# A change to a kernel

A Trainium2 kernel in raw Bass. Each change is traced through the code before it is run; then its result is given, and at the end why.

## The inputs

From the reference program:

~~~python
D_MODEL = 1024
BATCH = 1
SEQ = 1024
DEPTH = 1
GRID_W = 64
CTX_LEN = 256
N_MOD = 6
D_MIX = D_MODEL
D_REC = D_MIX // 2
REC_HEADS = 8
REC_HEAD_DIM = D_REC // REC_HEADS
CONV_W = 4
LRU_C = 8.0
D_POOL = D_MIX // 4
POOL_WINDOWS = (2, 4, 8, 16)
POOL_GROUP = D_POOL // len(POOL_WINDOWS)
D_FOUR = D_MIX - D_REC - D_POOL
FOUR_HEADS = 4
FOUR_HEAD_DIM = D_FOUR // FOUR_HEADS
D_IN = 2 * D_REC + D_POOL + D_FOUR
N_GROUPS = 4
EXPERTS_PER_GROUP = 4
N_EXPERTS = N_GROUPS * EXPERTS_PER_GROUP
TOP_K_EXPERT = 2
D_EXPERT = 512
EPS = 1e-6
kernel_name = 'hybrid_rglru_pool_fourier_hmoe_dit'
~~~

The reference program's inputs, by name, type and shape:

~~~text
x: float32 [1, 1024, 1024]
c: float32 [1, 1024]
ctx: float32 [1, 256, 1024]
c_ctx: float32 [1024]
mod_w: float32 [1, 1024, 6144]
mod_b: float32 [1, 6144]
norm_mix_g: float32 [1, 1024]
norm_ffn_g: float32 [1, 1024]
w_in: float32 [1, 1024, 1536]
conv_w: float32 [1, 4, 512]
conv_b: float32 [1, 512]
rec_gate_a_w: float32 [1, 2, 8, 64, 64]
rec_gate_a_b: float32 [1, 2, 512]
rec_gate_x_w: float32 [1, 2, 8, 64, 64]
rec_gate_x_b: float32 [1, 2, 512]
rec_lambda: float32 [1, 2, 512]
pool_w: float32 [1, 4, 64, 64]
pool_scale: float32 [1, 256]
fourier_w: float32 [1, 4, 64, 64]
w_out: float32 [1, 1024, 1024]
router_group_w: float32 [1, 1024, 4]
router_group_b: float32 [1, 4]
router_expert_w: float32 [1, 1024, 16]
router_expert_b: float32 [1, 16]
expert_w_gate: float32 [1, 16, 1024, 512]
expert_w_up: float32 [1, 16, 1024, 512]
expert_w_down: float32 [1, 16, 512, 1024]
final_norm_g: float32 [1024]
~~~

## The kernel

This version passes the check below. Parts that the changes do not touch are left out, as marked.

~~~python
from contextlib import ExitStack
import numpy as np
import concourse.bass as bass
from concourse import mybir
F32 = mybir.dt.float32
F32R = mybir.dt.float32r
BF16 = mybir.dt.bfloat16
I32 = mybir.dt.int32
ALU = mybir.AluOpType
ACT = mybir.ActivationFunctionType
AX = mybir.AxisListType
P = 128
D = 1024
KD = D // P
SEQ = 1024
NT = SEQ // P
CTX = 256
NC_ = CTX // P
ROWS, COLS = 16, 64
D_REC, D_POOL, D_FOUR = 512, 256, 256
D_IN = 2 * D_REC + D_POOL + D_FOUR
NI = D_REC // P
TOT = CTX + SEQ
HALF = 512
GRID_PAD = 8
NE, NG, EPG = 16, 4, 4
DE = 512
KE = DE // P
EPS = 1e-6
GELU_C = float(np.sqrt(2.0 / np.pi))
MAXT = SEQ * 2 // P + NE
TAB = MAXT + 2
NFLD = 5
CO = {}
# ... lines 35 to 40 left out
NCONST = _at
PV = {}
# ... lines 43 to 47 left out
NPV = _at
def constants():
    c = np.zeros((P, NCONST), np.float32)
    def put(name, value):
        c[:, CO[name][0]:CO[name][1]] = value
# ... lines 53 to 81 left out
def build(nc, x, c, ctx, c_ctx, mod_w, mod_b, norm_mix_g, norm_ffn_g, w_in, conv_w, conv_b, gate_a_w, gate_a_b,
          gate_x_w, gate_x_b, lam, pool_w, pool_scale, fourier_w, w_out, rg_w, rg_b, re_w, re_b, wg, wu, wd,
          final_g, consts, dft, out):
    xn_d = nc.dram_tensor("normed_rows", [SEQ, D], F32).ap()
    x1_d = nc.dram_tensor("mixed_rows", [SEQ, D], F32).ap()
    y_d = nc.dram_tensor("expert_rows", [MAXT, P, D], F32).ap()
    es = ExitStack()
    with es:
# ... lines 90 to 92 left out
        def at(name, shape, dt, off):
            size = int(np.prod(shape[1:])) * (2 if dt == BF16 else 4)
            assert base + off + size <= end, (name, base + off + size - end)
            free_at[0] = max(free_at[0], off + size)
            return nc.alloc_sbuf_tensor_at(name, list(shape), dt, offset=base + off)
        cursor = [0]
        def keep(name, shape, dt=F32):
            off = cursor[0]
            size = int(np.prod(shape[1:])) * (2 if dt == BF16 else 4)
            cursor[0] += (size + 31) // 32 * 32
            return at(name, shape, dt, off)
        def sem(name):
            return es.enter_context(nc.semaphore(name))
        bank = [es.enter_context(nc.psum_tensor(f"bank{i}", [P, HALF], F32)) for i in range(8)]
# ... lines 107 to 115 left out
        stat = keep("stat", [P, 64])
        LG = keep("LG", [P, NT, NG + NE])
# ... lines 118 to 121 left out
        PHASE = cursor[0]
        def K(name):
            return cst[:, CO[name][0]:CO[name][1]]
        ident, ones = K("ident"), K("ones")
        def V(name, i=None):
            a, b = PV[name]
            return pv[:, a:b] if i is None else pv[:, a + i:a + i + 1]
# ... lines 129 to 140 left out
        macc = at("macc", [P, D], F32, o); o += 4096
        rec0 = o
        RH = [at(f"RH{d}", [P, TOT], F32, o + 5120 * d) for d in range(2)]
        IH = [at(f"IH{d}", [P, TOT], F32, o + 10240 + 5120 * d) for d in range(2)]
        AA = [at(f"AA{d}", [P, TOT], F32, o + 20480 + 5120 * d) for d in range(2)]
        Q = at("Q", [P, TOT], F32, o + 30720); o += 35840
        U = [at(f"U{d}", [P, TOT], F32, o + 5120 * d) for d in range(2)]; o += 10240
        ZPL = TOT + 6
# ... lines 149 to 161 left out
        wfb = at("wfb", [P, 2, P], F32, o); o += 1024
        csw = at("csw", [P, 2, 256], F32, PHASE + 32768 + 6 * 4096)
        wpb = at("wpb", [P, 2, P], F32, o); o += 1024
        lamw = at("lamw", [P, 6, 2 * NI], F32, o); o += 192
        hb_ = at("hb_", [P, 4, NI], F32, o); o += 64
        NX = 3
# ... lines 168 to 170 left out
        h2 = at("h2", [P, KD, P], F32, rec0 + 28672)
        o = PHASE
        WP = at("WP", [P, KE, 2, 3 * D], F32R, o); o += KE * 2 * 3 * D * 4
        raw = at("raw", [P, KE, 3 * D], F32, o); o += KE * 3 * D * 4
# ... lines 175 to 180 left out
        RK = at("RK", [P, NE, NT], F32, o); o += 512
        rkt = at("rkt", [P, NT], F32, o); o += 32
        RV = at("RV", [P, NE, NT, NFLD], BF16, o); o += 1280
# ... lines 184 to 188 left out
        R_ = {}
# ... lines 190 to 194 left out
            v_ = rs[:, ra:ra + size]
            if n_ == "rem":
                v_ = v_.rearrange("p (e t) -> p e t", t=NT)
            elif len(sh_) == 1:
                v_ = v_.rearrange("p (t a) -> p t a", a=4)
            elif len(sh_) == 2:
                v_ = v_.rearrange("p (t a b) -> p t a b", a=4, b=4)
            R_[n_] = v_
            ra += size
        NF = 4
        fa = [at(f"fa{n}", [P, D], F32, PHASE + 4096 * n) for n in range(NF)]
        fb = [at(f"fb{n}", [P, D], F32, PHASE + 16384 + 4096 * n) for n in range(NF)]
        fj = [at(f"fj{n}", [P, D], F32, PHASE + 32768 + 4096 * n) for n in range(2)]
        fx = at("fx", [P, NT, D], F32, PHASE + 98304)
        gfin = at("gfin", [P, D], F32, PHASE + 98304 + 32768)
        s_cst = sem("consts_in")
        s_prow = sem("param_rows_in")
        s_x = sem("x_in")
        s_rw = sem("router_in")
        s_bd = sem("blockdiag_in")
        s_gb2 = sem("mix_gate_bias_in")
        s_gb5 = sem("ffn_gate_bias_in")
# ... lines 217 to 245 left out
        s_y = sem("recurrent_done")
        s_gp = sem("gelu_poly")
        s_gth = sem("gelu_tanh")
        s_gel = sem("gelu_ready")
# ... lines 250 to 259 left out
        s_macc = sem("mod_summed")
        s_m25 = sem("mod_product")
        s_mrow = sem("mod_ready")
        s_mix = sem("mix_ready")
        s_mixu = sem("mix_taken")
# ... lines 265 to 306 left out
        s_held = sem("pool_held")
        s_end = sem("experts_finished")
        s_zp = sem("conv_pads_zeroed")
        s_tri = sem("bf16_constants")
        s_tpa = sem("h_ready_scalar")
        s_tpv = sem("h_ready_vector")
        s_hgu = sem("gate_up_hi")
        s_hdn = sem("down_hi")
        s_pch = sem("prepare_chain")
        s_fg = [sem(f"expert_rows_in{n}") for n in range(NF)]
        s_gb3 = sem("shift_bias_in")
        s_gb4 = sem("scale_bias_in")
        s_gff = sem("ffn_gain_in")
        s_fl = [sem(f"sums_in{n}") for n in range(NF)]
        s_fx1 = sem("final_sum")
        s_fs = sem("final_square")
        s_fm = sem("final_mean")
        s_fr = sem("final_root")
        s_fo = sem("final_row")
        s_out = [sem(f"out_stored{n}") for n in range(NF)]
        COLT = [("x", 0), ("g", 0), ("p", 0), ("x", 1), ("g", 1), ("p", 1), ("x", 2), ("g", 2), ("x", 3), ("g", 3),
                ("f", 0), ("f", 1)]
        OFF = {"x": 0, "g": D_REC, "p": 2 * D_REC, "f": 2 * D_REC + D_POOL}
        GATES_AFTER = {("p", 0): 0, ("p", 1): 1, ("g", 2): 2, ("g", 3): 3}
        UNITS = [(ct, part) for ct in COLT for part in ((("c",) if ct[0] == "x" else ()) + (0, 1))]
        UNIT = {u: n for n, u in enumerate(UNITS)}
        GPARTS = [(CTX, HALF), (CTX + HALF, HALF), (0, CTX)]
        GUNITS = [(i, d, g, q) for i in range(NI) for d in range(2) for g in range(2) for q in range(3)]
        NMC = 6 * D // 256
        MORD = (0, 1, 2, 5, 3, 4)
        MCH = D // 256
        block = es.enter_context(nc.Block())
        @block.sync
        def _(sp):
# ... lines 341 to 353 left out
            def load_mod(n):
                if 2 <= n < 2 * MCH + 2:
                    sp.wait_ge(s_modu, n - 1)
                if n >= 2 * MCH + 2:
                    sp.wait_ge(s_modv, n - 1 - 2 * MCH)
                a = MORD[n // MCH] * D + n % MCH * 256
                sp.dma_start(mring[:, n % 2], mv[:, :, a:a + 256]).then_inc(s_mod[n % 2], 16)
# ... lines 361 to 368 left out
            def load_win(n):
                if n >= 3:
                    sp.wait_ge(s_z, UNIT[(COLT[n - 3], 1)] + 1)
                a = OFF[COLT[n][0]] + COLT[n][1] * P
                sp.dma_start(wring[:, n % 3], wv[:, :, a:a + P]).then_inc(s_win[n % 3], 16)
# ... lines 374 to 376 left out
            for d in range(2):
                for g, w in enumerate((gate_a_w, gate_x_w)):
                    for h in range(2):
                        sp.dma_start(bdg[64 * h:64 * h + 64, 2 * d + g, :, 64 * h:64 * h + 64],
# ... lines 381 to 434 left out
            def load_gate_up(e, j):
                for g, w in enumerate((wg, wu)):
                    a = w[0, e] if isinstance(e, int) else w[0, e].rearrange("a k n -> (a k) n")
                    sp.dma_start(raw[:, j, g * D:(g + 1) * D].rearrange("p (k n) -> p k n", n=HALF),
                                 a[2 * P * j:2 * P * (j + 1), :].rearrange("(k p) n -> p k n", p=P)).then_inc(s_rgu[j], 16)
            def load_down(e, j):
                a = wd[0, e] if isinstance(e, int) else wd[0, e].rearrange("a h n -> (a h) n")
                sp.dma_start(raw[:, j, 2 * D:], a[j * P:(j + 1) * P, :]).then_inc(s_rdn[j], 16)
# ... lines 443 to 445 left out
            for n in range(2):
                sp.wait_ge(s_xnd[n], 16 * (NT // 2))
            sp.wait_ge(s_mrow, 8)
            for j in range(KE):
                load_gate_up(0, j)
# ... lines 451 to 458 left out
                    load_down(bass.ds(e, 1), j)
            for j in range(KE):
                sp.wait_ge(s_logu[j], NE)
                sp.wait_ge(s_lod[j], NE)
            for h in range(2):
                sp.dma_start(fx[:, 4 * h:4 * h + 4], x1v[:, 4 * h:4 * h + 4]).then_inc(s_fl[h], 16)
            sp.dma_start(gfin[:], final_g.partition_broadcast(P)).then_inc(s_gf, 16)
            ov = out[0].rearrange("(t p) d -> p t d", p=P)
            for t in range(NT):
                n = t % NF
                sp.wait_ge(s_fo, t + 1)
                sp.dma_start(ov[:, t], fb[n][:]).then_inc(s_out[n], 16)
            for n in range(NF):
                sp.wait_ge(s_out[n], 16 * (NT // NF))
        @block.gpsimd
        def _(pool):
            pool.memset(g5[:], 0.0).then_inc(s_zero, 1)
            pool.memset(held[:], 0.0).then_inc(s_held, 1)
            pool.memset(zpad[:], 0.0).then_inc(s_zp, 1)
            pool.memset(bdg[:], 0.0).then_inc(s_bd0, 1)
            pool.memset(wfb[:], 0.0).then_inc(s_bd0, 1)
            pool.memset(wpb[:], 0.0).then_inc(s_bd0, 1)
            pool.wait_ge(s_cst, 16)
            pool.tensor_copy(tri_b[:], K("tri")).then_inc(s_tri, 1)
            pool.tensor_copy(ones_b[:], ones).then_inc(s_tri, 1)
            chain = [0]
            def link(ins):
                chain[0] += 1
                ins.then_inc(s_pc, 1)
                pool.wait_ge(s_pc, chain[0])
            def add(o_, a_, b_):
                return pool.tensor_tensor(o_, a_, b_, ALU.add)
# ... lines 491 to 523 left out
            def hold(n):
                pool.wait_ge(s_held, n + 1)
                pool.tensor_tensor(held[:], held[:], held[:], ALU.mult).then_inc(s_held, 1)
            def split_down(e1, j):
                pool.wait_ge(s_hdn, 4 * e1 + j + 1)
                pool.tensor_tensor(WP[:, j, 1, 2 * D:], raw[:, j, 2 * D:], WP[:, j, 0, 2 * D:].bitcast(F32),
                                   ALU.subtract).then_inc(s_lod[j], 1)
            def gather(q):
                pool.wait_ge(s_ids, q + 1)
                if not isinstance(q, int):
                    hold(q - 2)
                pool.indirect_dma_start(out=xg[:], out_offset=None, in_=xn_d,
                                        in_offset=bass.IndirectOffsetOnAxis(ap=idg[:, 0:1], axis=0)).then_inc(s_xg, 16)
            for n in range(2):
# ... lines 538 to 543 left out
            W = pool.value_load(tab[0:1, 3, 0:1], min_val=NE, max_val=MAXT)
            with pool.Fori(0, MAXT // 2) as it:
                with pool.If(2 * it < W):
                    for par in range(2):
                        s = 2 * it + par
                        L = pool.value_load(tab[0:1, 2, bass.ds(s, 1)], min_val=0, max_val=1)
# ... lines 550 to 554 left out
                                split_down(E1, j)
            Wl = pool.value_load(tab[0:1, 3, 1:2], min_val=NE, max_val=MAXT)
            for n in range(2):
                pool.wait_ge(s_ys[n], 8 * Wl + 16)
            pool.wait_ge(s_xg, 16 * Wl + 32)
            hold(Wl)
            pool.memset(stat[:, 63:64], 0.0).then_inc(s_end, 1)
            y_rows = y_d.rearrange("s p d -> (s p) d")
            for t in range(NT):
                n = t % NF
                if t >= NF:
                    pool.wait_ge(s_out[n], 16 * (t // NF))
                for a, buf in enumerate((fa, fb)):
                    pool.indirect_dma_start(out=buf[n][:], out_offset=None, in_=y_rows,
                                            in_offset=bass.IndirectOffsetOnAxis(ap=pos[:, a, t:t + 1], axis=0))\
                        .then_inc(s_fg[n], 16)
        @block.tensor
        def _(pe):
            pe.wait_ge(s_cst, 16)
            pe.wait_ge(s_prow, 16 * len(PV))
            pe.transpose(bank[7][:, 0:NPV], prow[0:NPV, :], ident[0:NPV, 0:NPV]).then_inc(s_pvp, 1)
            pe.wait_ge(s_silu, 1)
            for n in range(2 * MCH):
                pe.wait_ge(s_mod[n % 2], 16 * (n // 2 + 1))
                for h in range(2):
# ... lines 580 to 600 left out
            for m in range(2):
                for q, name in enumerate(("cos64", "sin64")):
                    mm = pe.matmul(bank[7][:, (2 * m + q) * P:(2 * m + q + 1) * P], K(name), wfb[:, m, :],
                                   start=True, stop=True)
            mm.then_inc(s_csw, 1)
            pe.wait_ge(s_tpa, 12)
            pe.wait_ge(s_tpv, 12)
            def z_tile(n):
                ct = COLT[n]
                pe.wait_ge(s_win[n % 3], 16 * (n // 3 + 1))
                for part in ((("c",) if ct[0] == "x" else ()) + (0, 1)):
                    u = UNIT[(ct, part)]
                    if u >= 4:
                        pe.wait_ge(s_zu, u - 3)
                    o_ = bank[u % 4][:, 0:CTX] if part == "c" else bank[u % 4][:]
                    for k in range(KD):
                        src = hTc[:, k, :] if part == "c" else hT[:, k, part * HALF:(part + 1) * HALF]
                        mm = pe.matmul(o_, wring[:, n % 3, k, :], src, start=k == 0, stop=k == KD - 1)
                    mm.then_inc(s_z, 1)
                    last = mm
                return last
            def gates(i):
                pe.wait_ge(s_conv, i + 1)
                for d in range(2):
                    for g in range(2):
                        for q, (a, w) in enumerate(GPARTS):
                            n = GUNITS.index((i, d, g, q))
                            if n >= 3:
                                pe.wait_ge(s_gu, n - 2)
                            pe.matmul(bank[4 + n % 3][:, 0:w], bdg[:, 2 * d + g, i, :], U[i % 2][:, a:a + w],
                                      start=True, stop=True).then_inc(s_g, 1)
            def mod_product(m):
                i = MORD.index(m) - 2
                pe.wait_ge(s_macc, i + 1)
                for h in range(2):
                    if i + h:
                        pe.wait_ge(s_mrow, 2 * i + h)
                    pe.matmul(bank[7][:], ones, macc[:, h * HALF:(h + 1) * HALF], start=True,
                              stop=True).then_inc(s_m25, 1)
            MOD_AFTER = {5: 2, 7: 5, 9: 3, 11: 4}
            pe.wait_ge(s_cswc, 1)
            for n, ct in enumerate(COLT):
                z_tile(n)
                if ct in GATES_AFTER:
                    gates(GATES_AFTER[ct])
                if n in MOD_AFTER:
                    mod_product(MOD_AFTER[n])
            NU = len(UNITS)
            pe.wait_ge(s_zu, NU)
            pe.wait_ge(s_pd, 2)
            for i in range(NT):
                u = NU + i
                pe.wait_ge(s_zu, u - 3)
                for m, zf in enumerate((zf0, zf1)):
                    mm = pe.matmul(bank[u % 4][:, m * 256:(m + 1) * 256], zf[:, i * P:(i + 1) * P], csw[:, m, :],
                                   start=True, stop=True)
                mm.then_inc(s_z, 1)
            pe.wait_ge(s_mrow, 8)
            pe.wait_ge(s_gu, len(GUNITS))
            for m in range(2):
                for h in range(2):
                    q = 2 * m + h
                    if q >= 2:
                        pe.wait_ge(s_py, q - 1)
                    pe.matmul(bank[6 + q % 2][:], wpb[:, m, :], yT[:, 4 + m, h * HALF:(h + 1) * HALF], start=True,
                              stop=True).then_inc(s_pm, 1)
            pe.wait_ge(s_zu, NU + NT)
            for k in range(NT):
# ... lines 669 to 679 left out
            def out_proj(t):
                for h in range(2):
                    u = 2 * t + h
                    if u >= 4:
                        pe.wait_ge(s_mixu, u - 3)
                    for k in range(KD):
                        mm = pe.matmul(bank[u % 4][:], yT[:, k, t * P:(t + 1) * P],
                                       wout_sb[:, k, h * HALF:(h + 1) * HALF], start=k == 0, stop=k == KD - 1)
                    mm.then_inc(s_mix, 1)
            def turn(t):
                pe.wait_ge(s_xn, t + 1)
                if t >= 1:
                    pe.wait_ge(s_h2, t)
                for k in range(KD):
                    mm = pe.transpose(bank[4 + k // 4][:, (k % 4) * P:(k % 4 + 1) * P], xs[t % 2][:, k * P:(k + 1) * P],
                                      ident)
                mm.then_inc(s_t2, 1)
            def logits(t):
                pe.wait_ge(s_h2, t + 1)
                if t >= 1:
                    pe.wait_ge(s_lg, t)
                for k in range(KD):
                    mm = pe.matmul(bank[6][:, 0:NG + NE], h2[:, k, :], rw[:, k, :], start=k == 0, stop=k == KD - 1)
                mm.then_inc(s_lgp, 1)
# ... lines 704 to 721 left out
            def slot_numbers(q, E1, first=False):
                pe.wait_ge(s_oh, q + 1)
                if not first or q:
                    pe.wait_ge(s_idf, q)
                for i in range(NT):
                    mm = pe.matmul(bank[2][:, 0:NFLD], oh[:, i, :],
                                   RV[:, E1, i, :] if isinstance(E1, int) else
                                   RV[:, bass.ds(E1, 1), i, :].rearrange("p a n -> p (a n)"),
                                   start=i == 0, stop=i == NT - 1)
                mm.then_inc(s_idx, 1)
            def turn_rows(q, r):
                if r == 0:
                    pe.wait_ge(s_xg, 16 * q + 16)
                for k in range(4):
                    kk = 4 * r + k
                    mm = pe.transpose(bank[(3, 6)[r]][:, k * P:(k + 1) * P], xg[:, kk * P:(kk + 1) * P], ident)
                mm.then_inc(s_xgt, 1)
# ... lines 739 to 752 left out
            def turn_hidden(s, h):
                pe.wait_ge(s_hid, 2 * s + h + 1)
                for j in range(2 * h, 2 * h + 2):
                    mm = pe.transpose(bank[(7, 0)[h]][:, j * P:(j + 1) * P], sg[:, j * P:(j + 1) * P], ident)
                mm.then_inc(s_hT, 1)
# ... lines 758 to 772 left out
            W = pe.value_load(tab[0:1, 3, 0:1], min_val=NE, max_val=MAXT)
# ... lines 774 to 776 left out
            with pe.Fori(0, MAXT // 2) as it:
                with pe.If(2 * it < W):
                    for par in range(2):
                        s = 2 * it + par
                        E = pe.value_load(tab[0:1, 0, bass.ds(s, 1)], min_val=0, max_val=NE - 1)
# ... lines 782 to 795 left out
        def _(act):
            A_ = act.activation
# ... lines 798 to 802 left out
            for t in range(NT + NC_):
                src = ctxt[:, t] if t < NC_ else xt[:, t - NC_]
                if t >= 2:
                    act.wait_ge(s_ss, t - 1)
                A_(AA[t % 2][:, 0:D], src, ACT.Square, accum_out=stat[:, t:t + 1]).then_inc(s_ss, 1)
            act.wait_ge(s_ms, 1)
            A_(stat[:, 0:10], stat[:, 0:10], ACT.Sqrt).then_inc(s_sq, 1)
            def h_unit(n):
                part = n // KD
                k = n % KD
                g = 1 if part == 0 else 0
                dst = hTc[:, k, :] if part == 0 else hT[:, k, (part - 1) * HALF:part * HALF]
                return k, g, dst, bank[n % 4][:, 0:CTX if part == 0 else HALF]
# ... lines 816 to 838 left out
            def take_g(i):
                if i >= 2:
                    act.wait_ge(s_y, i - 1)
                if i >= 1:
                    act.wait_ge(s_gel, i)
                for part in (0, 1):
                    u = UNIT[(("g", i), part)]
                    act.wait_ge(s_z, u + 1)
                    A_(gz[i % 2][:, part * HALF:(part + 1) * HALF], bank[u % 4][:], ACT.Copy)
                    A_(gt[:, part * HALF:(part + 1) * HALF], bank[u % 4][:], ACT.Square).then_inc(s_zu, 1)
            def gelu_tanh(i):
                act.wait_ge(s_gp, i + 1)
                A_(gt[:], gt[:], ACT.Tanh, scale=GELU_C).then_inc(s_gth, 1)
            def take_p(m):
                for part in (0, 1):
                    u = UNIT[(("p", m), part)]
                    act.wait_ge(s_z, u + 1)
                    A_(yT[:, 4 + m, part * HALF:(part + 1) * HALF], bank[u % 4][:], ACT.Copy).then_inc(s_zu, 1)
            def take_f(m):
                if m == 0:
                    act.wait_ge(s_m25, 8)
                else:
                    act.wait_ge(s_conv, NI)
                for part in (0, 1):
                    u = UNIT[(("f", m), part)]
                    act.wait_ge(s_z, u + 1)
                    A_((zf0, zf1)[m][:, part * HALF:(part + 1) * HALF], bank[u % 4][:], ACT.Copy).then_inc(s_zu, 1)
# ... lines 866 to 882 left out
            def rec_root(i):
                for d in range(2):
                    act.wait_ge(s_rm, 2 * i + d + 1)
                    A_(RH[d][:], RH[d][:], ACT.Sqrt, scale=0.25).then_inc(s_rr, 1)
# ... lines 887 to 910 left out
            NU = len(UNITS)
# ... lines 912 to 922 left out
            for t in range(NT):
                act.wait_ge(s_x1, t + 1)
                A_(xm[t % 2][:], xr[t % NX][:], ACT.Square, accum_out=stat[:, 10 + t:11 + t]).then_inc(s_ss2, 1)
                act.wait_ge(s_ms2, t + 1)
                A_(stat[:, 18 + t:19 + t], stat[:, 10 + t:11 + t], ACT.Sqrt).then_inc(s_rt2, 1)
                act.wait_ge(s_t2, t + 1)
                if t >= 1:
# ... lines 930 to 937 left out
            def hi_gate_up(e1, j):
                act.wait_ge(s_rgu[j], 32 * e1 + 32)
                A_(WP[:, j, 0, 0:2 * D], raw[:, j, 0:2 * D], ACT.Copy).then_inc(s_hgu, 1)
            def hi_down(e1, j):
                act.wait_ge(s_rdn[j], 16 * e1 + 16)
                A_(WP[:, j, 0, 2 * D:], raw[:, j, 2 * D:], ACT.Copy).then_inc(s_hdn, 1)
            def hi_rows(q, p2, r):
                act.wait_ge(s_xgt, 2 * q + r + 1)
                A_(xp[:, p2, 0, 4 * r:4 * r + 4, :], bank[(3, 6)[r]][:].rearrange("p (k n) -> p k n", n=P),
                   ACT.Copy).then_inc(s_xgh, 1)
# ... lines 948 to 956 left out
            W = act.value_load(tab[0:1, 3, 0:1], min_val=NE, max_val=MAXT)
            with act.Fori(0, MAXT // 2) as it:
                with act.If(2 * it < W):
                    for par in range(2):
                        s = 2 * it + par
                        L = act.value_load(tab[0:1, 2, bass.ds(s, 1)], min_val=0, max_val=1)
# ... lines 963 to 985 left out
            for t in range(NT):
                act.wait_ge(s_fx1, t + 1)
                if t >= 2:
                    act.wait_ge(s_fs, t - 1)
                A_(fj[t % 2][:], fx[:, t], ACT.Square, accum_out=stat[:, 28 + t:29 + t]).then_inc(s_fs, 1)
                act.wait_ge(s_fm, t + 1)
                A_(stat[:, 36 + t:37 + t], stat[:, 28 + t:29 + t], ACT.Sqrt).then_inc(s_fr, 1)
        @block.vector
        def _(dve):
            chain = [0]
            def link(ins):
                chain[0] += 1
                ins.then_inc(s_dv, 1)
                dve.wait_ge(s_dv, chain[0])
# ... lines 1000 to 1004 left out
            link(tt(lamw[:, 0], lamw[:, 2], lamv, ALU.max))
            ts(lamw[:, 2], lamw[:, 2], 0.0, None, ALU.max).then_inc(s_lam, 1)
            for d in range(2):
                ts(hb_[:, 2 * d], V("ba")[:, d * NI:(d + 1) * NI], 0.5, None, ALU.mult)
                ts(hb_[:, 2 * d + 1], V("bx")[:, d * NI:(d + 1) * NI], 0.5, None, ALU.mult)
            link(dve.memset(stat[:], 0.0))
            dve.memset(stat[:, 62:63], 0.0).then_inc(s_pv, 1)
            dve.wait_ge(s_sil, 1)
            sc_ = silu_c[:].rearrange("p a k -> p (a k)")
            link(stt(out=sc_, in0=sc_, scalar=1.0, in1=pv[:, 0:2 * KD], op0=ALU.add, op1=ALU.mult))
            ts(sc_, sc_, 0.5, None, ALU.mult).then_inc(s_silu, 1)
            dve.wait_ge(s_lame, 1)
            e_, s2_, p_, s_ = lamw[:, 1], lamw[:, 3], lamw[:, 4], lamw[:, 5]
# ... lines 1018 to 1027 left out
            ts(s_, p_, -4.0, None, ALU.mult)
            ts(p_, p_, 4.0, None, ALU.mult).then_inc(s_lamc, 1)
            dve.wait_ge(s_ss, NT + NC_)
            ts(stat[:, 0:10], stat[:, 0:10], 1.0 / D, EPS, ALU.mult, ALU.add).then_inc(s_ms, 1)
            dve.wait_ge(s_sq, 1)
            link(dve.reciprocal(stat[:, 0:10], stat[:, 0:10]))
            for t in range(NT + NC_):
                src = ctxt[:, t] if t < NC_ else xt[:, t - NC_]
                ts(src, src, stat[:, t:t + 1], None, ALU.mult).then_inc(s_xs, 1)
            dve.wait_ge(s_modu, 2 * MCH)
            m01 = bank[6][:, 0:4 * KD].rearrange("p (j g) -> p j g", g=2)
# ... lines 1039 to 1044 left out
            for n in range(1, 3 * KD, 2):
# ... lines 1046 to 1049 left out
                ts(dst, bank[n % 4][:, 0:CTX if part == 0 else HALF], sc_mix[:, k, g:g + 1], sh_mix[:, k, g:g + 1],
                   ALU.mult, ALU.add).then_inc(s_tpv, 1)
            def conv(i):
                dve.wait_ge(s_zu, UNIT[(("x", i), 1)] + 1)
                for a, b, w in ((0, 0, CTX), (CTX, CTX + 3, SEQ)):
                    u = U[i % 2][:, a:a + w]
                    for tap in (0, 1, 3):
                        ins = stt(out=u, in0=zpad[:, b + tap:b + tap + w], scalar=V("convw", tap * NI + i), in1=u,
                                  op0=ALU.mult, op1=ALU.add)
                        if tap != 3:
                            link(ins)
                ins.then_inc(s_conv, 1)
            def gelu_poly(i):
                dve.wait_ge(s_zu, UNIT[(("g", i), 1)] + 1)
                link(ts(gt[:], gt[:], 0.044715, 1.0, ALU.mult, ALU.add))
                tt(gt[:], gt[:], gz[i % 2][:], ALU.mult).then_inc(s_gp, 1)
            def gelu_end(i):
                dve.wait_ge(s_gth, i + 1)
                stt(out=gz[i % 2][:], in0=gt[:], scalar=1.0, in1=gz[i % 2][:], op0=ALU.add,
                    op1=ALU.mult).then_inc(s_gel, 1)
            def rec_input(i):
                for d in range(2):
                    dve.wait_ge(s_ra, 2 * i + d + 1)
                    stt(out=IH[d][:], in0=IH[d][:], scalar=1.0, in1=U[i % 2][:], op0=ALU.add, op1=ALU.mult)
                    if d:
                        dve.wait_ge(s_rm, 2 * i + 1)
                    link(tt(Q[:], AA[d][:], AA[d][:], ALU.mult))
                    stt(out=RH[d][:], in0=Q[:], scalar=1.0, in1=RH[d][:], op0=ALU.add, op1=ALU.mult).then_inc(s_rm, 1)
            def rec_scan(i):
                for d in range(2):
                    dve.wait_ge(s_rr, 2 * i + d + 1)
                    link(tt(IH[d][:], IH[d][:], RH[d][:], ALU.mult))
                    if d == 0:
                        link(dve.tensor_tensor_scan(RH[0][:], AA[0][:], IH[0][:], 0.0, ALU.mult, ALU.add))
                    else:
                        r = lambda b_, lo, hi: b_[:, lo:hi][:, ::-1]
                        link(dve.tensor_tensor_scan(r(RH[1], 0, CTX), r(AA[1], 0, CTX), r(IH[1], 0, CTX), 0.0,
                                                    ALU.mult, ALU.add))
                        link(dve.tensor_tensor_scan(r(RH[1], CTX, TOT), r(AA[1], CTX, TOT), r(IH[1], CTX, TOT),
                                                    RH[1][:, 0:1], ALU.mult, ALU.add))
                link(tt(RH[0][:, CTX:], RH[0][:, CTX:], RH[1][:, CTX:], ALU.add))
                stt(out=yT[:, i, :], in0=gz[i % 2][:], scalar=0.5, in1=RH[0][:, CTX:], op0=ALU.mult,
                    op1=ALU.mult).then_inc(s_y, 1)
            def mod_sums(m):
                for q in range(MCH):
                    n = MORD.index(m) * MCH + q
                    dve.wait_ge(s_mod[n % 2], 16 * (n // 2 + 1))
                    dst = macc[:, q * 256:(q + 1) * 256]
                    for k in range(KD):
                        ck = silu_c[:, 0, k:k + 1]
                        if k == 0:
                            link(ts(dst, mring[:, n % 2, k, :], ck, None, ALU.mult))
                        else:
                            ins = stt(out=dst, in0=mring[:, n % 2, k, :], scalar=ck, in1=dst, op0=ALU.mult,
                                      op1=ALU.add)
                            if k < KD - 1:
                                link(ins)
                    ins.then_inc(s_modv, 1)
                    dve.wait_ge(s_modv, n + 1 - 2 * MCH)
                dve.memset(stat[:, 62:63], 0.0).then_inc(s_macc, 1)
            def mod_end(m):
                i = MORD.index(m) - 2
                g = {2: g2, 5: g5, 3: shr, 4: scr}[m]
                dve.wait_ge({2: s_gb2, 5: s_gb5, 3: s_gb3, 4: s_gb4}[m], 16)
                for h in range(2):
                    dve.wait_ge(s_m25, 2 * i + h + 1)
                    tt(g[:, h * HALF:(h + 1) * HALF], g[:, h * HALF:(h + 1) * HALF], bank[7][:],
                       ALU.add).then_inc(s_mrow, 1)
                if m == 4:
                    dve.wait_ge(s_mrow, 8)
                    dve.wait_ge(s_gff, 16)
                    link(stt(out=scr[:], in0=scr[:], scalar=1.0, in1=gff[:], op0=ALU.add, op1=ALU.mult))
            conv(0)
            gelu_poly(0)
            mod_sums(2)
            gelu_end(0)
            rec_input(0)
            conv(1)
            rec_scan(0)
            gelu_poly(1)
            mod_end(2)
            mod_sums(5)
            gelu_end(1)
            rec_input(1)
            conv(2)
            rec_scan(1)
            gelu_poly(2)
            mod_end(5)
            mod_sums(3)
            gelu_end(2)
            rec_input(2)
            conv(3)
            rec_scan(2)
            gelu_poly(3)
            mod_end(3)
            mod_sums(4)
            gelu_end(3)
            rec_input(3)
            rec_scan(3)
            mod_end(4)
            for m in range(2):
                dve.wait_ge(s_fc, m + 1)
                cs = (gt, Q)[m]
                tt(yT[:, 6 + m, 0:HALF], cs[:, 0:HALF], bank[2 + m][:], ALU.add)
                tt(yT[:, 6 + m, HALF + 1:SEQ][:, ::-1], cs[:, 1:HALF], bank[2 + m][:, 1:HALF], ALU.subtract)
                dve.tensor_copy(yT[:, 6 + m, HALF:HALF + 1], bank[4 + m][:, 0:1]).then_inc(s_fy, 1)
            for t in range(NT + 1):
                if t < NT:
                    xb, tmp = xr[t % NX], xm[t % 2]
# ... lines 1159 to 1165 left out
                    dve.wait_ge(s_ss2, t + 1)
                    ts(stat[:, 10 + t:11 + t], stat[:, 10 + t:11 + t], 1.0 / D, EPS, ALU.mult,
                       ALU.add).then_inc(s_ms2, 1)
                    dve.wait_ge(s_rt2, t + 1)
                    link(dve.reciprocal(stat[:, 18 + t:19 + t], stat[:, 18 + t:19 + t]))
                    if t >= 2:
                        dve.wait_ge(s_xnd[t % 2], 16 * (t // 2))
                        dve.wait_ge(s_t2, t - 1)
                    link(stt(out=xs[t % 2][:], in0=xb[:], scalar=stat[:, 18 + t:19 + t], in1=scr[:], op0=ALU.mult,
                             op1=ALU.mult))
                    tt(xs[t % 2][:], xs[t % 2][:], shr[:], ALU.add).then_inc(s_xn, 1)
# ... lines 1177 to 1184 left out
            def b4(a):
                return a.unsqueeze(2).to_broadcast([P, NT, 4])
            def first_max(src, mx, hot, key, km):
                link(dve.tensor_reduce(mx, src, AX.X, ALU.max))
                link(tt(key, src, b4(mx), ALU.is_equal))
                link(tt(key, key, f4, ALU.mult))
                link(dve.tensor_reduce(km, key, AX.X, ALU.max))
                link(tt(hot, key, b4(km), ALU.is_equal))
# ... lines 1193 to 1196 left out
            first_max(R_["les"], R_["m1"], R_["oh1"], R_["key"], R_["km"])
            link(stt(out=R_["les"], in0=R_["oh1"], scalar=-3e38, in1=R_["les"], op0=ALU.mult, op1=ALU.add))
            first_max(R_["les"], R_["m2"], R_["oh2"], R_["key"], R_["km"])
            tt(R_["ex"], R_["m2"], R_["m1"], ALU.subtract).then_inc(s_e1, 1)
            dve.wait_ge(s_e2, 1)
            link(dve.tensor_reduce(R_["pg"], R_["d"], AX.X, ALU.add))
            dve.wait_ge(s_e2, 2)
            link(ts(R_["w1"], R_["ex"], 1.0, None, ALU.add))
            link(tt(R_["w1"], R_["w1"], R_["pg"], ALU.mult))
            link(ts(R_["w1"], R_["w1"], 2.0, None, ALU.mult))
# ... lines 1207 to 1243 left out
            link(dve.tensor_tensor_scan(inc, K("ones")[:, 0:NE], nt_, 0.0, ALU.mult, ALU.add))
# ... lines 1245 to 1278 left out
            def lo_gate_up(e1, j):
                dve.wait_ge(s_hgu, 4 * e1 + j + 1)
                tt(WP[:, j, 1, 0:2 * D], raw[:, j, 0:2 * D], WP[:, j, 0, 0:2 * D].bitcast(F32),
                   ALU.subtract).then_inc(s_logu[j], 1)
            NLINK = 2
            def plink(q, ins, k):
                ins.then_inc(s_pch, 1)
                dve.wait_ge(s_pch, NLINK * q + k)
            def prepare_slots(q, E1, T1):
                rk1 = RK[:, E1, :] if isinstance(E1, int) else RK[:, bass.ds(E1, 1), :].rearrange("p a n -> p (a n)")
                s0 = K("slot0")[:, 0:1] if isinstance(T1, int) else K("slot0")[:, bass.ds(T1, 1)]
                plink(q, ts(rkt[:], rk1, s0, None, ALU.subtract), 1)
                if not isinstance(q, int) or q:
                    dve.wait_ge(s_idx, q)
                tt(oh[:], K("iota").unsqueeze(1).to_broadcast([P, NT, P]),
                   rkt[:].unsqueeze(2).to_broadcast([P, NT, P]), ALU.is_equal).then_inc(s_oh, 1)
            def slot_ids(q):
                dve.wait_ge(s_idx, q + 1)
                if not isinstance(q, int) or q:
                    dve.wait_ge(s_pch, NLINK * q)
                dve.tensor_copy(idf[:, 0:NFLD], bank[2][:, 0:NFLD]).then_inc(s_idf, 1)
                dve.wait_ge(s_idf, q + 1)
                if not isinstance(q, int) or q:
                    dve.wait_ge(s_xg, 16 * q)
                tt(idg[:], idf[:, 0:1], idf[:, 1:2], ALU.add).then_inc(s_ids, 1)
            def slot_gates(q, p2):
                dve.tensor_reduce(gcol[:, p2], idf[:, 2:5], AX.X, ALU.add).then_inc(s_pch, 1)
            def lo_rows(q, p2, r):
                dve.wait_ge(s_xgh, 2 * q + r + 1)
                tt(xp[:, p2, 1, 4 * r:4 * r + 4, :], bank[(3, 6)[r]][:].rearrange("p (k n) -> p k n", n=P),
                   xp[:, p2, 0, 4 * r:4 * r + 4, :].bitcast(F32), ALU.subtract).then_inc(s_xgr, 1)
# ... lines 1310 to 1322 left out
            W = dve.value_load(tab[0:1, 3, 0:1], min_val=NE, max_val=MAXT)
            with dve.Fori(0, MAXT // 2) as it:
                with dve.If(2 * it < W):
                    for par in range(2):
                        s = 2 * it + par
                        L = dve.value_load(tab[0:1, 2, bass.ds(s, 1)], min_val=0, max_val=1)
# ... lines 1329 to 1336 left out
                        dve.wait_ge(s_sg, s + 1)
                        stt(out=sg[:], in0=sg[:], scalar=1.0, in1=bank[0][:], op0=ALU.add,
                            op1=ALU.mult).then_inc(s_sil2, 1)
                        dve.wait_ge(s_sil2, s + 1)
# ... lines 1341 to 1357 left out
                        for h in range(2):
                            hs = slice(h * HALF, (h + 1) * HALF)
                            stt(out=ysc[:, par, hs], in0=bank[4 + h][:], scalar=gcol[:, par, 0:1], in1=g5[:, hs],
                                op0=ALU.mult, op1=ALU.mult).then_inc(s_ye, 1)
                        dve.wait_ge(s_ye, 2 * s + 4)
                        slot_gates(s + 2, par)
            for h in range(2):
                dve.wait_ge(s_fl[h], 16)
            dve.wait_ge(s_gf, 16)
            def final_sum(t):
                n = t % NF
                dve.wait_ge(s_fg[n], 32 * (t // NF + 1))
                link(tt(fa[n][:], fa[n][:], fb[n][:], ALU.add))
                tt(fx[:, t], fx[:, t], fa[n][:], ALU.add).then_inc(s_fx1, 1)
            def final_row(t):
                dve.wait_ge(s_fs, t + 1)
                ts(stat[:, 28 + t:29 + t], stat[:, 28 + t:29 + t], 1.0 / D, EPS, ALU.mult, ALU.add).then_inc(s_fm, 1)
                dve.wait_ge(s_fr, t + 1)
                link(dve.reciprocal(stat[:, 36 + t:37 + t], stat[:, 36 + t:37 + t]))
                stt(out=fb[t % NF][:], in0=fx[:, t], scalar=stat[:, 36 + t:37 + t], in1=gfin[:], op0=ALU.mult,
                    op1=ALU.mult).then_inc(s_fo, 1)
            for t in range(NT):
                final_sum(t)
                if t >= 1:
                    final_row(t - 1)
            final_row(NT - 1)
_INS = ["x", "c", "ctx", "c_ctx", "mod_w", "mod_b", "norm_mix_g", "norm_ffn_g", "w_in", "conv_w", "conv_b",
        "rec_gate_a_w", "rec_gate_a_b", "rec_gate_x_w", "rec_gate_x_b", "rec_lambda", "pool_w", "pool_scale",
        "fourier_w", "w_out", "router_group_w", "router_group_b", "router_expert_w", "router_expert_b",
        "expert_w_gate", "expert_w_up", "expert_w_down", "final_norm_g"]
def kernel(**inputs):
# ... lines 1389 to 1393 left out
    for name in _INS + ["consts", "dft"]:
        a = {"consts": packed, "dft": dft}[name] if name in ("consts", "dft") else np.ascontiguousarray(inputs[name])
        arrays[f"in_{name}"] = a
        args.append(nc.dram_tensor(f"in_{name}", a.shape, mybir.dt.from_np(a.dtype), kind="ExternalInput").ap())
    args.append(nc.dram_tensor("result", (1, SEQ, D), F32, kind="ExternalOutput").ap())
# ... lines 1399 to 1402 left out
~~~

## The check

Each version is built for the chip and then run in the instruction-level simulator with its race detector on. The run must end, and the outputs must be finite and agree with the reference within bounds. A version can fail by a data race, a semaphore race, a deadlock, NaN or inf, wrong values, a read of memory that it has not written, or a refusal by the build. The simulator fills memory that was never written with NaN and refuses most reads of bytes that still belong to an earlier tile.

## Change 1, to the kernel above

~~~diff
--- before.py
+++ after.py
@@ -201,10 +201,9 @@
                 v_ = v_.rearrange("p (t a b) -> p t a b", a=4, b=4)
             R_[n_] = v_
             ra += size
-        NF = 4
-        fa = [at(f"fa{n}", [P, D], F32, PHASE + 4096 * n) for n in range(NF)]
-        fb = [at(f"fb{n}", [P, D], F32, PHASE + 16384 + 4096 * n) for n in range(NF)]
-        fj = [at(f"fj{n}", [P, D], F32, PHASE + 32768 + 4096 * n) for n in range(2)]
+        fa = [at(f"fa{n}", [P, D], F32, PHASE + 4096 * n) for n in range(NT)]
+        fb = [at(f"fb{n}", [P, D], F32, PHASE + 32768 + 4096 * n) for n in range(NT)]
+        fj = [at(f"fj{n}", [P, D], F32, PHASE + 65536 + 4096 * n) for n in range(2)]
         fx = at("fx", [P, NT, D], F32, PHASE + 98304)
         gfin = at("gfin", [P, D], F32, PHASE + 98304 + 32768)
         s_cst = sem("consts_in")
@@ -313,17 +312,17 @@
         s_hgu = sem("gate_up_hi")
         s_hdn = sem("down_hi")
         s_pch = sem("prepare_chain")
-        s_fg = [sem(f"expert_rows_in{n}") for n in range(NF)]
+        s_fg = [sem(f"expert_rows_in{n}") for n in range(NT)]
         s_gb3 = sem("shift_bias_in")
         s_gb4 = sem("scale_bias_in")
         s_gff = sem("ffn_gain_in")
-        s_fl = [sem(f"sums_in{n}") for n in range(NF)]
+        s_fl = [sem(f"x1_back{n}") for n in range(2)]
         s_fx1 = sem("final_sum")
         s_fs = sem("final_square")
         s_fm = sem("final_mean")
         s_fr = sem("final_root")
         s_fo = sem("final_row")
-        s_out = [sem(f"out_stored{n}") for n in range(NF)]
+        s_out = sem("out_stored")
         COLT = [("x", 0), ("g", 0), ("p", 0), ("x", 1), ("g", 1), ("p", 1), ("x", 2), ("g", 2), ("x", 3), ("g", 3),
                 ("f", 0), ("f", 1)]
         OFF = {"x": 0, "g": D_REC, "p": 2 * D_REC, "f": 2 * D_REC + D_POOL}
@@ -465,11 +464,9 @@
             sp.dma_start(gfin[:], final_g.partition_broadcast(P)).then_inc(s_gf, 16)
             ov = out[0].rearrange("(t p) d -> p t d", p=P)
             for t in range(NT):
-                n = t % NF
                 sp.wait_ge(s_fo, t + 1)
-                sp.dma_start(ov[:, t], fb[n][:]).then_inc(s_out[n], 16)
-            for n in range(NF):
-                sp.wait_ge(s_out[n], 16 * (NT // NF))
+                sp.dma_start(ov[:, t], fb[t][:]).then_inc(s_out, 16)
+            sp.wait_ge(s_out, 16 * NT)
         @block.gpsimd
         def _(pool):
             pool.memset(g5[:], 0.0).then_inc(s_zero, 1)
@@ -561,13 +558,10 @@
             pool.memset(stat[:, 63:64], 0.0).then_inc(s_end, 1)
             y_rows = y_d.rearrange("s p d -> (s p) d")
             for t in range(NT):
-                n = t % NF
-                if t >= NF:
-                    pool.wait_ge(s_out[n], 16 * (t // NF))
                 for a, buf in enumerate((fa, fb)):
-                    pool.indirect_dma_start(out=buf[n][:], out_offset=None, in_=y_rows,
+                    pool.indirect_dma_start(out=buf[t][:], out_offset=None, in_=y_rows,
                                             in_offset=bass.IndirectOffsetOnAxis(ap=pos[:, a, t:t + 1], axis=0))\
-                        .then_inc(s_fg[n], 16)
+                        .then_inc(s_fg[t], 16)
         @block.tensor
         def _(pe):
             pe.wait_ge(s_cst, 16)
@@ -637,14 +631,14 @@
                         pe.wait_ge(s_mrow, 2 * i + h)
                     pe.matmul(bank[7][:], ones, macc[:, h * HALF:(h + 1) * HALF], start=True,
                               stop=True).then_inc(s_m25, 1)
-            MOD_AFTER = {5: 2, 7: 5, 9: 3, 11: 4}
+            MOD_AFTER = {3: 2, 6: 5, 9: 3, 11: 4}
             pe.wait_ge(s_cswc, 1)
             for n, ct in enumerate(COLT):
                 z_tile(n)
+                if n in MOD_AFTER:
+                    mod_product(MOD_AFTER[n])
                 if ct in GATES_AFTER:
                     gates(GATES_AFTER[ct])
-                if n in MOD_AFTER:
-                    mod_product(MOD_AFTER[n])
             NU = len(UNITS)
             pe.wait_ge(s_zu, NU)
             pe.wait_ge(s_pd, 2)
@@ -1365,16 +1359,15 @@
                 dve.wait_ge(s_fl[h], 16)
             dve.wait_ge(s_gf, 16)
             def final_sum(t):
-                n = t % NF
-                dve.wait_ge(s_fg[n], 32 * (t // NF + 1))
-                link(tt(fa[n][:], fa[n][:], fb[n][:], ALU.add))
-                tt(fx[:, t], fx[:, t], fa[n][:], ALU.add).then_inc(s_fx1, 1)
+                dve.wait_ge(s_fg[t], 32)
+                link(tt(fa[t][:], fa[t][:], fb[t][:], ALU.add))
+                tt(fx[:, t], fx[:, t], fa[t][:], ALU.add).then_inc(s_fx1, 1)
             def final_row(t):
                 dve.wait_ge(s_fs, t + 1)
                 ts(stat[:, 28 + t:29 + t], stat[:, 28 + t:29 + t], 1.0 / D, EPS, ALU.mult, ALU.add).then_inc(s_fm, 1)
                 dve.wait_ge(s_fr, t + 1)
                 link(dve.reciprocal(stat[:, 36 + t:37 + t], stat[:, 36 + t:37 + t]))
-                stt(out=fb[t % NF][:], in0=fx[:, t], scalar=stat[:, 36 + t:37 + t], in1=gfin[:], op0=ALU.mult,
+                stt(out=fb[t][:], in0=fx[:, t], scalar=stat[:, 36 + t:37 + t], in1=gfin[:], op0=ALU.mult,
                     op1=ALU.mult).then_inc(s_fo, 1)
             for t in range(NT):
                 final_sum(t)
~~~

### Trace

1. The hunks in order.
 - Buffers: `NF` goes; `fa`, `fb` grow from four to eight buffers, at PHASE+0 and PHASE+32768; `fj` moves to PHASE+65536.
 - Semaphores: `s_fg` gets 8 entries, `s_fl` 2, `s_out` becomes one.
 - Sync: output stores read `fb[t]`, all increment `s_out`, one wait for `16 * NT`.
 - Gpsimd: gathers go to `buf[t]`, count on `s_fg[t]`; the `s_out[n]` wait is removed.
 - Tensor: `MOD_AFTER` becomes `{3: 2, 6: 5, 9: 3, 11: 4}`, and `mod_product` comes before `gates`. This touches bank 7, `s_macc`, `s_mrow`, `s_m25`.
 - Vector: `final_sum` and `final_row` use index `t`, and wait `s_fg[t]` at 32.

2. Addresses. `fa` covers offsets 0 to 32768, `fb` 32768 to 65536, `fj` 65536 to 73728. `fx` starts at 98304 and `gfin` at 131072. Nothing overlaps inside the final set, and 73728 is below addresses already granted, so the assert in `at` cannot newly fire.

3. Which live tile lies under the new range? `WP` is at PHASE with 4·2·3072·4 = 98304 bytes, 24576 per `j`. The old range of 40960 covered `j` 0 and part of 1; the new one covers `j` 0, 1 and 2 exactly. Could a gather land while `WP[:, 2]` is still read or written? The gathers follow `pool.wait_ge(s_ys[n], 8 * Wl + 16)`, which counts stored expert rows. A stored row follows `s_ye`, whose `stt` reads the down product in banks 4 and 5, and that product contracts over all four `j`. The splits of expert 15 are consumed by those matmuls. `s_logu[j]` and `s_lod[j]` end at NE = 16, so no seventeenth expert is split. The bodies of `gate_up` and `down` are left out, but the row output needs both products whatever their inner order. The prefetch beyond the last slot, `slot_gates(s + 2, par)` and the gathers, uses `xg`, `idf` and `gcol`, not `WP`. The same wait that protects `j` 0 therefore protects `j` 2.

4. `fj` at 65536 lies in `WP[:, 2]` too. ACT writes it only after `act.wait_ge(s_fx1, t + 1)`, and `s_fx1` follows a `final_sum` that waited for gathers issued after that same `s_ys` wait. The reuse of `fj[t % 2]` is held by `s_fs` at t - 1: for t = 2 it waits 1, for t = 7 it waits 6.

5. Do the removed waits leave a hazard? Formerly gather t = 4 overwrote `fb[0]` while the store of t = 0 might read it. Now t = 0, 4 and 7 use `fb[0]`, `fb[4]` and `fb[7]`, each gathered once, summed once, rewritten once and stored once. `final_row(t)` overwrites `fb[t]` after `final_sum(t)` read it: that read was linked through `s_dv`. The store waits `s_fo` at t + 1. `fa[t]` is never reused.

6. Semaphore counts. Two gathers add 16 each to `s_fg[t]`, and the wait asks for the full 32, so partial completions cannot satisfy it. `s_out` receives 8·16 = 128, waited for only at 128. The Trainium skill warns (DMA: Bandwidth & Descriptors) that in-flight DMAs sharing one semaphore confuse intermediate waits; here there is no intermediate wait, and the full total means every store landed. `s_fl` is indexed by h in 0 and 1 at both ends. The number of semaphores falls by one (+4, -2, -3).

7. Up to 16 gathers may now be queued without a pause, against 8 before the first store wait. Each has 128 rows of 4096 bytes. The Trainium skill names a descriptor overflow of the Pool carveout as a hang cause, but gives no figure that turns this queue into one; the gathers wait on nothing behind themselves.

8. Does the earlier `mod_product` form a cycle with DVE? COLT index 3 is x1. `mod_product(2)` has i = 0 and waits `s_macc` 1. DVE reaches `mod_sums(2)` after `conv(0)` and `gelu_poly(0)`, which need x0 and g0, indices 0 and 1. No later column is needed.

9. Index 6 is x2. `mod_product(5)` waits `s_macc` 2 and `s_mrow` 1, then 2. DVE must pass `rec_input(0)`, `conv(1)` (x1, index 3), `rec_scan(0)`, `gelu_poly(1)` (g1, index 4) and `mod_end(2)` (product at index 3). `rec_scan(0)` needs ACT's `rec_root(0)`, whose place in ACT's order is left out. Could ACT first wait for g2, now behind the product? `take_g(2)` itself waits `s_y` 1, which `rec_scan(0)` gives, so `rec_root(0)` must precede it. `take_g(1)` likewise precedes `take_g(2)`, through `s_gel` 2.

10. Index 9 is g3, where `mod_product(3)` now precedes `gates(3)`. It waits `s_macc` 3. `mod_sums(3)` follows `rec_scan(1)`, `gelu_poly(2)` (index 7) and `mod_end(5)` (index 6), all before `conv(3)`. `gates(3)` waits `s_conv` 4, given after `mod_sums(3)`, so ACT cannot finish `rec_gates(3)` before the sums this product needs. Index 11 is f1 with no gates: `mod_sums(4)` follows `rec_input(2)`, `conv(3)`, `rec_scan(2)`, `gelu_poly(3)` and `mod_end(3)`, and none needs more than g3 and gates(2). `take_f(0)` waits `s_m25` 8; z units 26 and 27 need `s_zu` 23 and 24, which indices 0 to 9 supply.

11. What of the loads on the sync queue? `load_win(n)` waits for z of column n - 3, and `load_mod(n)` for `s_modv` from chunk 10 on, for `s_modu` before that. For index 3, chunks 8 to 11 must be issued before `load_win(7)`, which waits for g1. For index 6, chunks 12 to 15 must come before `load_win(10)`, which waits for g2. The previous version already demanded them before `load_win(9)` and `load_win(11)`, since `conv(1)` and `conv(2)` follow those sums. The interleaving of these calls is left out, so a cycle is neither shown nor excluded here. In the other direction the move relaxes the chain, since `load_mod(14)` needs a sum after `mod_end(2)`, now enabled earlier.

12. Bank 7 and `macc`. PE waits `s_cswc` 1 before the loop, so the earlier csw result is taken. For i = 0, h = 1 it waits `s_mrow` 1; for i = 1 it waits 2 and 3; at i = 3 it waits 6 and 7. That orders each overwrite after the DVE read of bank 7. `mod_sums(5)` rewrites `macc` only after `mod_end(2)` saw `s_m25` 2, so both readers have completed. `gates` uses banks 4 to 6, hence no collision with 7. Values and order of increments are unchanged.

13. Weighing: the final stage closes by distinct buffers and full-count waits. The riskiest new access is the gather into `WP[:, 2]`, closed by `pool.wait_ge(s_ys[n], 8 * Wl + 16)`. The only residue is a hang through the unseen load order on the sync queue, which no printed line establishes. The forecast is a pass.

Verdict before the run: it passes the check (chance of passing: 80 in 100).

### Result

The version deadlocked.

~~~text
DeadlockException: Deadlock detected!
simulate(): machine quiescent with 19 timeline(s) still parked — deadlock:
  core 0 I-1116: parked on SemWait { wait: SyncWait { sync_type: semaphore, id: 157, ant_name: Some("mod_ready"), wait_mode: sem_ge_imm, wait_value: Some(1), wait_reg: None }, receive_overhead_ns: 29 }
  core 0 I-241: parked on SemWait { wait: SyncWait { sync_type: semaphore, id: 112, ant_name: Some("modw_used_by_dve"), wait_mode: sem_ge_imm, wait_value: Some(5), wait_reg: None }, receive_overhead_ns: 0 }
  core 0 I-2445: parked on SemWait { wait: SyncWait { sync_type: semaphore, id: 133, ant_name: Some("z_ready"), wait_mode: sem_ge_imm, wait_value: Some(11), wait_reg: None }, receive_overhead_ns: 8 }
[cut]
~~~

## Trying a fix

`mod_ready` at 1 is the `pe.wait_ge(s_mrow, 2 * i + h)` of `mod_product(2)`, with i = 0 and h = 1. That count comes from `mod_end(2)`, which DVE reaches after `gelu_poly(1)`, which needs both parts of g1 taken. `z_ready` at 11 is unit 10, g1 part 0, awaited by `take_g(1)`. The key 3 in `MOD_AFTER` puts the product ahead of g1, index 4: a cycle. `modw_used_by_dve` at 5 is `load_mod(14)`, held behind it; the message is cut there. Key 6 repeats the slip: h = 1 of `mod_product(5)` waits for 3, from `mod_end(5)`, after `gelu_poly(2)`, but g2 is index 7. With DVE's order as it is, the second half of each of these two products must follow its g column. Index 4 would do for g1 only if `rec_root(0)`, left out, needs no p1; index 5 avoids that question.

~~~diff
--- before.py
+++ after.py
@@ -632,5 +632,5 @@
                     pe.matmul(bank[7][:], ones, macc[:, h * HALF:(h + 1) * HALF], start=True,
                               stop=True).then_inc(s_m25, 1)
-            MOD_AFTER = {3: 2, 6: 5, 9: 3, 11: 4}
+            MOD_AFTER = {5: 2, 7: 5, 9: 3, 11: 4}
             pe.wait_ge(s_cswc, 1)
             for n, ct in enumerate(COLT):
~~~

g1 and g2 now precede the products whose second halves need them, as g3 at index 9 already does. The products stay ahead of `gates`. That order is safe if ACT takes g1, g2 and g3 before their gate results; the `s_y` wait at i - 1 in `take_g` suggests it for g2 and g3, but left-out lines decide. The final stage, which the deadlock hid, has distinct buffers and full-count waits, and no space total changes. A pass is likely. Chance of passing: 86 in 100.

The patched version passed the check.

The pass confirms that key 5 for product 2 and key 7 for product 5 break both cycles, with the swap before `gates` and the final stage kept. It does not settle ACT's left-out order in general, or index 4, and the patched version was not run on a chip. The patch cures the fault but gives up the earlier column for both. The function `rec_root` is printed; what is left out is the place of its calls in ACT's order.

## Why change 1 failed

The rule comes from the code: a wait on an in-order engine stream must not depend on an instruction issued after it there. Before the change, product 2 followed column 5 and product 5 column 7, so g1 and g2 were already issued.

A chip would hang too, since the code itself makes the cycle; not run there. The debugging page of the Trainium skill names unsatisfiable waits as a cause of hangs.

The trace in hindsight. Step 8 failed: it tested `mod_product(2)` only against `s_macc` 1 and closed with "No later column is needed". The wait on `s_mrow` 1 for h = 1 was taken up in step 12 as protection of bank 7, without asking who supplies it. Step 9 even listed `gelu_poly(1)` (g1, index 4) as lying before `mod_end(2)`, but counted the product at index 3 as finished.

Following one increment, `mod_end(2)` back to `gelu_poly(1)` to column 4, would have shown the cycle.

Step 9 gave the i = 1 waits as 1, then 2; they are 2 and 3, as step 12 has it. It also missed the same slip at index 6. Step 11's remark that `load_mod(14)` is enabled earlier is false. Step 13 was wrong to call the unseen load order the only residue: printed lines make this cycle, and the patched version leaves that order alone and passes.

To carry over. When work is moved earlier in an engine's stream, trace each of its waits, including those between its parts that free a shared bank, back through the other engines' program order, and check that no link needs work issued after the wait on that same stream.
